# A change to a kernel

A Trainium2 kernel in raw Bass. Each change is traced through the code before it is run; then its result is given, and at the end why.

## The inputs

From the reference program:

~~~python
D_MODEL = 1024
BATCH = 1
SEQ = 256
DEPTH = 1
MEM_LEN = 256
EPS = 1e-6
S5_WIDTH = 512
S5_GROUP = 16
S5_GROUPS = S5_WIDTH // S5_GROUP
S5_STATE = 64
SGU_WIDTH = 1024
SGU_HEADS = 8
SGU_HEAD_DIM = SGU_WIDTH // SGU_HEADS
CHUNK = 128
XATTN_HEADS = 4
XATTN_HEAD_DIM = D_MODEL // XATTN_HEADS
D_FF = ((8 * D_MODEL // 3 + 255) // 256) * 256
OFF_U = S5_WIDTH
OFF_V = OFF_U + SGU_WIDTH
OFF_GA = OFF_V + SGU_WIDTH
OFF_GB = OFF_GA + D_MODEL
IN_COLS = OFF_GB + D_MODEL
DEPTH_2 = 2
HEAD_DIM = 64
NA_HEADS = 8
NA_WIDTH = NA_HEADS * HEAD_DIM
GRID_W = 64
NA_KH_MAX = 8
NA_KW = 16
NA_QCOLS = 16
NA_KCOLS = NA_QCOLS + NA_KW
SW_HEADS = 8
SW_KV_HEADS = 2
SW_GROUP = SW_HEADS // SW_KV_HEADS
SW_WIDTH = SW_HEADS * HEAD_DIM
SW_KV_WIDTH = SW_KV_HEADS * HEAD_DIM
SW_WINDOW = 128
SW_BLOCK = 128
ROT_DIM = HEAD_DIM // 4
ROPE_THETA = 500000.0
OFF_QNA = NA_WIDTH
OFF_KNA = 2 * NA_WIDTH
OFF_VNA = 3 * NA_WIDTH
OFF_QSW = OFF_VNA + SW_WIDTH
OFF_KSW = OFF_QSW + SW_KV_WIDTH
def setup_inputs(seed=0):
    out = dict(first_inputs(seed))
    for name, value in second_inputs(seed + 1).items():
        if name != "x":
            out[name + "_2"] = value
    return out
def setup_inputs(seed=0):
    import zlib
    import numpy as np
    out = dict(_drawn_inputs(seed))
    spreads = {}
    factors = {'mix_norm_g': 4.813,
     's5_lam_re': 64.0,
     's5_lam_im': 25.248,
     's5_log_step': 28.939,
     's5_b_re': 40.496,
     's5_b_im': 40.928,
     's5_c_re': 40.96,
     's5_c_im': 40.208,
     'sgu_ln_g': 8.0,
     'sgu_ln_b': 8.0,
     'sgu_bias': 7.67,
     'xattn_norm_g': 8.0,
     'mem_norm_g': 8.0,
     'ffn_norm_g': 4.039,
     'final_norm_g': 2.759,
     'emb_ln_g_2': 2.87,
     'emb_ln_b_2': 2.811,
     'b_gate_2': 8.0,
     'na_rpb_2': 8.0,
     'sw_sink_2': 8.0,
     'w_branch_na_2': 3.361,
     'w_branch_sw_2': 4.879,
     'w_out_2': 2.759}
    for name, (base, spread) in spreads.items():
        noise = np.random.default_rng([zlib.crc32(name.encode()), seed]).standard_normal(out[name].shape)
        drawn = base * np.exp(spread * noise) if base else spread * noise
        out[name] = __import__('jax').numpy.asarray(drawn.astype(out[name].dtype))
    for name, factor in factors.items():
        out[name] = (out[name] * factor).astype(out[name].dtype)
    return out
~~~

## The kernel

This version passes the check below. Parts that the changes do not touch are left out, as marked.

~~~python
from contextlib import ExitStack
import numpy as np
import concourse.bass as bass
from concourse import mybir
P = 128
TOK = 256
TB = TOK // P
D = 1024
KD = D // P
SLOTS = 7
CHUNK_F = 2048
BANKS = 8
# ... lines 13 to 22 left out
BLK = 2 * PAIRS
SPAN = 2
SCAN = TOK // SPAN
# ... lines 26 to 96 left out
def plan_units():
# ... lines 98 to 126 left out
    for m in range(2):
# ... lines 128 to 132 left out
        u += [(f"at{m}_s", 0), (f"at{m}_s", 1), (f"ga{m}", 3)]
        pair_units(u, f"at{m}", f"gb{m}", f"bna{m}")
# ... lines 135 to 165 left out
CHUNK_AT = {c: n for n, c in enumerate(CHUNKS)}
UNITS = plan_units()
SPLIT = split_plan()
# ... lines 169 to 178 left out
def build(nc, a, out):
    with ExitStack() as ctx:
        def sb(name, shape, dt=F32):
            return ctx.enter_context(nc.sbuf_tensor(name, shape, dt))
        def sem(name):
            return ctx.enter_context(nc.semaphore(name))
# ... lines 185 to 215 left out
        psum = ctx.enter_context(nc.psum_tensor("psum", [P, BANKS, BF], F32))
        with ExitStack() as early:
            def region(name, shape, dt=F32):
                return early.enter_context(nc.sbuf_tensor(name, shape, dt))
            sguT = region("sguT", [P, 8, P])
            big = region("big", [P, 16384])
            xT = region("xT", [P, KD, TOK])
            memT = region("memT", [P, KD, TOK])
# ... lines 224 to 230 left out
        with ExitStack() as dense:
            def operand(name, shape):
                return dense.enter_context(nc.sbuf_tensor(name, shape, F32R))
# ... lines 234 to 236 left out
            dense.enter_context(nc.sbuf_tensor("constants_stay_1", [P, 8192], F32))
# ... lines 238 to 246 left out
        mask = sb("mask", [P, TB, 8], F32R)
        sb("constants_stay_2", [P, 9216 - 2 * P - TB * 8])
        ysum = sb("ysum", [P, TB, D])
        w_h = sb("w_h", [P, SPLITS, CHUNK_F], F32R)
        h_h = sb("h_h", [P, TB, D], F32R)
        xe_h = sb("xe_h", [P, KD, P], F32R)
        xe_l = sb("xe_l", [P, KD, P], F32R)
        o_h = sb("o_h", [P, 2, BF], F32R)
        o_l = sb("o_l", [P, 2, BF], F32R)
        pick = sb("pick", [P, TB, P], F32R)
        pickT = sb("pickT", [P, TB, P], F32R)
        e_silu = sb("e_silu", [P, 2, 256])
        e_h = sb("e_h", [P, 2, 256])
        eT_h = sb("eT_h", [P, 2, 2, P], F32R)
        eT_l = sb("eT_l", [P, 2, 2, P], F32R)
        def view(region, lo, size, pat, **kw):
            return region[:, lo:lo + size].rearrange(pat, **kw)
        x_mem = view(big, 0, 2048, "p (b d) -> p b d", b=TB)
        n_mem = view(big, 2048, 2048, "p (b d) -> p b d", b=TB)
        states = view(big, 0, SCAN * 2 * BLK, "p (t r k) -> p t r k", r=2, k=BLK)
        raw_T = view(r_gb, 0, 2048, "p (k t) -> p k t", t=TOK)
        x_wide = view(r_v, 0, 256, "p (b m) -> p b m", b=TB)
        ln_v = view(r_k, 0, 2048, "p (a d) -> p a d", a=2)
        b_raw = view(r_zu, 0, 1024, "p (r k c) -> p r k c", r=2, k=BLK)
        pt = view(r_zu, 1024, 1024, "p (n k) -> p n k", k=BLK)
        b_tmp = view(r_v, 0, 1024, "p (r k c) -> p r k c", r=2, k=BLK)
        b_wide_f = [r_ga[:, :], big[:, 8192:10240]]
        b_wide = [w.rearrange("p (r k g c) -> p r k g c", r=2, k=BLK, g=2) for w in b_wide_f]
        bT = [w.rearrange("p (n m) -> p n m", m=P) for w in (r_v[:, :], big[:, 10240:12288])]
        cw = view(big, 12288, 2048, "p (r k m) -> p r k m", r=2, k=BLK)
        cw_lam = view(big, 14336, 2048, "p (r k m) -> p r k m", r=2, k=BLK)
        c_tmp = view(r_zu, 0, 1024, "p (k m) -> p k m", k=BLK)
        zuT = view(r_zu, 0, 2048, "p (k t) -> p k t", t=TOK)
        zv = view(r_zv, 0, 2048, "p (b d) -> p b d", b=TB)
        gaT = view(r_ga, 0, 2048, "p (k t) -> p k t", t=TOK)
        gbT = view(r_gb, 0, 2048, "p (k t) -> p k t", t=TOK)
        kT = view(r_k, 0, 2048, "p (k t) -> p k t", t=TOK)
        v_t = view(r_v, 0, 2048, "p (b d) -> p b d", b=TB)
# ... lines 285 to 290 stand in the diff
        att = [view(r_zv, 0, 1024, "p (n m) -> p n m", n=4),
               uT[:, :, :].rearrange("p a t -> p (a t)").rearrange("p (n m) -> p n m", n=4)]
        xq_h = wf_h[:, 2, :].rearrange("p (k t) -> p k t", t=TOK)
        xq_l = wf_l[:, 2, :].rearrange("p (k t) -> p k t", t=TOK)
        rrow = big[:, 8192:8448]
        rwide = big[:, 8448:8704].rearrange("p (b m) -> p b m", b=TB)
        z_t = view(big, 8192, 2048, "p (b d) -> p b d", b=TB)
        squares = big[:, 10240:11264]
        nabias = view(big, 7168, 4096, "p (h b m) -> p h b m", h=8, b=TB)
        bc = view(big, 11264, 4096, "p (n d) -> p n d", d=D)
        swmask = big[:, 15360:15872].rearrange("p (b m) -> p b m", b=TB)
        rope = big[:, 15872:15904].rearrange("p (b c f) -> p b c f", b=TB, c=2)
        wr = big[:, 15904:15968].rearrange("p (k e) -> p k e", e=8)
        before = big[:, 15968:16096]
        iota = big[:, 16096:16224]
        qk_t = view(r_gb, 0, 1536, "p (b d) -> p b d", b=TB)
        rtmp = view(r_zv, 0, 2048, "p (n b m) -> p n b m", n=8, b=TB)
        qnT = view(r_zu, 0, 1024, "p (k t) -> p k t", t=TOK)
        knT = view(r_zu, 1024, 1024, "p (k t) -> p k t", t=TOK)
        v_na = view(r_v, 0, 1024, "p (b d) -> p b d", b=TB)
        onT = view(r_v, 1024, 1024, "p (k t) -> p k t", t=TOK)
        qsT = view(r_k, 0, 1024, "p (k t) -> p k t", t=TOK)
        ksT = r_k[:, 1024:1280]
        v_sw = view(r_k, 1280, 256, "p (b d) -> p b d", b=TB)
        osT = view(r_zu, 0, 1024, "p (k t) -> p k t", t=TOK)
        slot_full = [sem(f"slot_full{i}") for i in range(SLOTS)]
        chunk_used = sem("chunk_used")
        bank_full = [sem(f"bank_full{i}") for i in range(BANKS)]
        bank_free = [sem(f"bank_free{i}") for i in range(BANKS)]
        loads = {n: sem("ld_" + n) for n in (
            "x0", "x1", "mem", "ident", "gains", "prm", "b", "lnv", "sgu", "sbias", "s5d", "cw", "bgate", "sink",
            "nab", "bc0", "ln1", "ln2", "consts")}
        dve_step = sem("dve_step")
        scan_step = sem("scan_step")
        var_ready = sem("var_ready")
        std_ready = sem("std_ready")
        square_ready = sem("square_ready")
        x_ready = sem("x_ready")
        rwide_ready = sem("rwide_ready")
        rrow_full = sem("rrow_full")
        gate_scaled = sem("gate_scaled")
        xn_ready = sem("xn_ready")
        xT_ready = sem("xT_ready")
        b_zeroed = sem("b_zeroed")
        memn_ready = sem("memn_ready")
        bwide_ready = sem("bwide_ready")
        angle_ready = sem("angle_ready")
# ... lines 338 to 343 stand in the diff
        m_ready = sem("m_ready")
        negm_ready = sem("negm_ready")
        exp_ready = sem("exp_ready")
        prob_ready = sem("prob_ready")
        g_full = sem("gate_full")
        u_full = sem("up_full")
        silu_ready = sem("silu_ready")
        hT_ready = sem("hT_ready")
        down_done = sem("down_done")
        xf_high = sem("xf_high")
        wf_high = sem("wf_high")
        wf_split = sem("wf_split")
        product_ready = sem("product_ready")
        wp_high = sem("wp_high")
        wp_split = sem("wp_split")
        m_split = sem("m_split")
        hf_high = sem("hf_high")
        acc_free = sem("acc_free")
        qk_roped = sem("qk_roped")
        bgate_halved = sem("bgate_halved")
        rexp_in = sem("rexp_in")
        rexp_out = sem("rexp_out")
        mask_ready = sem("mask_ready")
        xe_half_high = sem("xe_half_high")
        xe_half_low = sem("xe_half_low")
        gathered_half = sem("gathered_half")
        table_ready = sem("table_ready")
        pick_ready = sem("pick_ready")
        gathered = sem("gathered")
        w_high = sem("w_high")
        w_split = sem("w_split")
        w_used = sem("w_used")
        h_high = sem("h_high")
        h_split = sem("h_split")
        xe_high = sem("xe_high")
        xe_split = sem("xe_split")
        hT_high = sem("hT_high")
        hT_full = sem("hT_full")
# ... lines 382 to 394 left out
        def bank(u):
            return psum[:, UNIT_AT[u] % BANKS, :]
        def open_unit(pe, u):
            n = UNIT_AT[u]
            if n >= BANKS:
                pe.wait_ge(bank_free[n % BANKS], n // BANKS)
        def close_unit(last, u):
            last.then_inc(bank_full[UNIT_AT[u] % BANKS], 1)
        def take_unit(eng, u):
            n = UNIT_AT[u]
            eng.wait_ge(bank_full[n % BANKS], n // BANKS + 1)
        def free_unit(last, u):
            last.then_inc(bank_free[UNIT_AT[u] % BANKS], 1)
        def evacuated(eng, u):
            n = UNIT_AT[u]
            eng.wait_ge(bank_free[n % BANKS], n // BANKS + 1)
        def wp_slot(n):
            if n in BORROWED:
                return wf_h[:, 0, :], wf_l[:, 0, :]
            return wp_h[:, n % 2, :], wp_l[:, n % 2, :]
        def ff_bank(name, i):
            return (UNIT_AT[({"ffn": "t_in0", "dense": "t_in1"}[name], 0)] + 2 + i) % BANKS
        def acc_bank(name, b, c):
            return (UNIT_AT[({"ffn": "t_in0", "dense": "t_in1"}[name], 0)] + (6 if b else 0) + c) % BANKS
        def quarter(dst, u):
            return dst[:, 4 * (u % 2):4 * (u % 2) + 4, (u // 2) * P:(u // 2 + 1) * P]
        def in_fours(ap):
            return ap.rearrange("p (k t) -> p k t", k=4)
        def moe_parts(n, high, low):
            part, s = MOE_ORDER[n % MOE_CHUNKS]
            to = n % SPLITS
            if part == "down":
                return ring[:, n % SLOTS, :], high[:, to, :], low[:, to, :]
            half = part == "up"
            at = (n - half) % SLOTS
            both = ring[:, at:at + 2, :] if at + 1 < SLOTS else ring[:, ::-at, :]
            src = both[:, :, half * 1024:(half + 1) * 1024].rearrange("p a (k c) -> p a k c", k=4)
# ... lines 432 to 437 stand in the diff
        for name, heads in passes:
            head0[name] = n
            n += heads
        ff0 = {"ffn": 0, "dense": FF_STEPS, "moe": 2 * FF_STEPS}
        wf0 = {"ffn": 0, "dense": FF_CHUNKS}
        def sink_col(m, i):
            head = i // 2 + 4 * (i % 2)
            return sink[:, m, head:head + 1]
        block = ctx.enter_context(nc.Block())
        @block.sync
        def _(sp):
            for b in range(TB):
                sp.dma_start(h[:, b, :], a["x"][0, b * P:(b + 1) * P, :]).then_inc(loads[f"x{b}"], 16)
            for j in range(SLOTS):
                if j == 1:
                    sp.wait_ge(loads["x1"], 16)
                sp.dma_start(ring[:, j, :], a["stream"][j, :, :]).then_inc(slot_full[j], 16)
            with sp.Fori(1, MOE_C0 // SLOTS + 1) as r:
                for j in range(SLOTS):
                    sp.wait_ge(chunk_used, r * SLOTS - SLOTS + j + 1)
                    sp.dma_start(ring[:, j, :], a["stream"][bass.ds(r * SLOTS + j, 1), :, :]
                                 .rearrange("a p f -> (a p) f")).then_inc(slot_full[j], 16)
            def load_moe(p, n):
                sp.wait_ge(w_split, p * MOE_CHUNKS + MOE_FREED[n])
                j = n % SLOTS
                sp.dma_start(ring[:, j, :], a["stream"][bass.ds(p * MOE_CHUNKS + (MOE_C0 + n + SLOTS), 1), :, :]
                             .rearrange("a p f -> (a p) f")).then_inc(slot_full[j], 16)
            with sp.Fori(0, MOE_E - 1) as p:
                for n in range(MOE_CHUNKS):
                    load_moe(p, n)
            for n in range(MOE_CHUNKS - SLOTS):
                load_moe(MOE_E - 1, n)
            sp.wait_ge(table_ready, 1)
            n_over = sp.value_load(table[0:1, 1:2], min_val=0, max_val=OVER)
            with sp.If(n_over > 0):
                with sp.Fori(0, n_over) as p:
                    e = sp.value_load(table[0:1, bass.ds(p + 2, 1)], min_val=0, max_val=MOE_E - 1)
# ... lines 475 to 481 left out
        def _(pool):
# ... lines 483 to 493 left out
            def norm_load(m, which, used):
                pool.wait_ge(xn_ready, used)
                for n in range(2):
                    at = 3 + 4 * m + 2 * which + n
                    pool.dma_start(bc[:, 2 * which + n, :], a["bc"][at:at + 1, :].to_broadcast([P, D])
# ... lines 499 to 508 left out
        def _(pe):
# ... lines 510 to 517 left out
            def transposes(u0, src, n_units=4):
                for u in range(n_units):
                    open_unit(pe, (u0, u))
                    for j in range(2):
                        for b in range(TB):
                            last = nc.tensor.transpose(
                                bank((u0, u))[:, (2 * j + b) * P:(2 * j + b + 1) * P],
                                src[:, b, (2 * u + j) * P:(2 * u + j + 1) * P], ident[:, :])
                    close_unit(last, (u0, u))
            def block_transposes(u0, src, b):
                for half in range(2):
                    u = (u0, 2 * b + half)
                    open_unit(pe, u)
                    for k in range(4):
                        last = nc.tensor.transpose(bank(u)[:, k * P:(k + 1) * P],
                                                   src[:, b, (4 * half + k) * P:(4 * half + k + 1) * P], ident[:, :])
# ... lines 534 to 597 left out
            def split_b_block(unit, chunk, b, at, x_h=xf_h, x_l=xf_l, turned=None, filled=None):
                wh, wl = split_chunk(chunk)
                for k in range(KD):
# ... lines 601 to 604 left out
                    for i, (x, w) in enumerate(((x_h, wh), (x_h, wl), (x_l, wh))):
                        last = nc.tensor.matmul(bank(unit)[:, at * 256:(at + 1) * 256],
# ... lines 607 to 693 left out
            def pair_attention(name, q_of, k_of, v_of, turned, last_gate, gate_half, early):
                g0 = head0[name]
                for j in range(-1, PAIR_N + 1):
# ... lines 697 to 725 left out
                    if j == PAIR_N:
                        early()
# ... lines 728 to 839 left out
            for u0 in range(0, BLK // 2, 4):
# ... lines 841 to 845 left out
                for j in range(2):
                    for r in range(2):
                        for n in (1, 0):
                            for u in group:
# ... lines 850 to 852 left out
                                ch = uT[r0:r0 + 32, pair // 4, :]
                                earlier, later = ((ch[:, 0::2], ch[:, 1::2]) if blk < PAIRS else
                                                  (ch[:, ::-2], ch[:, 254::-2]))
                                last = nc.tensor.matmul(bank(("bu", u))[:, (2 * j + r) * SCAN:(2 * j + r + 1) * SCAN],
                                                        bT[n][r0:r0 + 32, r * 8 + blk // 4, :],
                                                        earlier if n else later, start=(n == 1), stop=(n == 0))
                                if j == r == 1 and n == 0:
                                    close_unit(last, ("bu", u))
            pe.wait_ge(cneg_ready, 1)
            open_unit(pe, ("kmat", 0))
            for d in range(2):
                for pair in range(PAIRS):
                    i, q = pair % 4, pair // 4
                    for r in range(2):
                        last = nc.tensor.matmul(bank(("kmat", 0))[32 * i:32 * i + 32, (4 * d + q) * 32:(4 * d + q + 1) * 32],
                                                b_wide[0][:, r, d * PAIRS + pair, :, :].rearrange("p g c -> p (g c)"),
                                                cw[:, r, d * PAIRS + pair, :], start=(r == 0), stop=(r == 1))
            close_unit(last, ("kmat", 0))
            for i in range(1, 4):
                form_a(("zu", i), ("k8", "w_in", 6 + i), xT)
            for i in range(4):
                form_a(("ga", i), ("k8", "w_in", 10 + i), xT)
            for i in range(4):
                form_a(("gb", i), ("k8", "w_in", 14 + i), xT)
            evacuated(pe, ("t_mem", 3))
            for i in range(4):
                form_a(("k", i), ("k8", "w_k", i), memT)
            for i in range(4):
                form_b(("v", i), ("k8", "w_v", i), memT)
            pe.wait_ge(zvn_ready, 1)
            pe.wait_ge(loads["sgu"], 16)
            pe.wait_ge(ones_ready, 1)
            for u in range(4):
                open_unit(pe, ("sgu", u))
                for j in range(2):
                    hd = 2 * u + j
                    for b in range(TB):
# ... lines 890 to 896 stand in the diff
                out = [[bank(("y", q))[32 * i:32 * i + 32, odd * SCAN:(odd + 1) * SCAN] for odd in range(2)]
                       for i in range(4)]
                for odd in range(2):
                    for i in range(4):
# ... lines 901 to 922 stand in the diff
            for i in range(3):
                form_a(("pb", i), ("k8", "w_proj_b", i), zuT)
            pe.wait_ge(yg_ready, 4)
            form_a4("glu", ("k4", "s5_w_glu", 0), ygT, 0)
            form_a(("pb", 3), ("k8", "w_proj_b", 3), zuT)
            pe.wait_ge(ya_ready, 2)
            for c in range(2):
                form_a4("pa", ("k4", "w_proj_a", c), yaT, 2 * c)
            first_b(("out", 0), ("k8", "w_out", 0), 0)
            turned_b("out", "t_xattn", xf_h, xf_l)
            evacuated(pe, ("t_xattn", 2))
            open_unit(pe, ("q", 0))
            close_unit(first_a(bank(("q", 0)), split_chunk(("k8", "w_q", 0)), xq_h, xq_l, "t_xattn", "out",
                               lambda last: release(last, ("k8", "w_q", 0))), ("q", 0))
            for i in (1, 2):
                split_a(("q", i), ("k8", "w_q", i), x_h=xq_h, x_l=xq_l)
            x_scores(0)
            x_scores(1)
            split_a(("q", 3), ("k8", "w_q", 3), x_h=xq_h, x_l=xq_l)
            x_transposes(0)
            x_scores(2)
            x_transposes(1)
            x_scores(3)
            x_values(0)
            x_values(1)
            x_transposes(2)
            x_transposes(3)
            x_values(2)
            x_values(3)
            turned_b("xo", "t_ffn", xq_h, xq_l)
            evacuated(pe, ("t_ffn", 2))
            ffn("ffn", UNIT_AT[("t_in0", 0)], True)
            for m in range(2):
                for b in range(TB):
                    pe.wait_ge(acc_free, 2 * m + b + 1)
                    pe.wait_ge(xn_ready, 1 + 4 * m + b)
                    block_transposes(f"t_in{m}", h, b)
# ... lines 960 to 985 left out
                def first_branch():
                    evacuated(pe, (f"at{m}_o", 3))
                    form_a4(f"bna{m}", ("k4", f"w_na_{m}", 0), onT, 0)
                evacuated(pe, (f"qk{m}", 3))
                pair_attention(f"at{m}",
# ... lines 991 to 997 left out
                evacuated(pe, (f"at{m}_o", PAIR_N - 1))
# ... lines 999 to 1162 left out
        def _(act):
            def load(dst, src, name):
                act.dma_start(dst, src).then_inc(loads[name], 16)
# ... lines 1166 to 1180 left out
            def copy_T_block(u0, dst, b):
                for u in (2 * b, 2 * b + 1):
                    take_unit(act, (u0, u))
                    free_unit(nc.scalar.activation(quarter(dst, u), in_fours(bank((u0, u))), ACT.Copy), (u0, u))
            def copy_T(u0, dst, gain=None):
                for u in range(4):
                    take_unit(act, (u0, u))
                    for j in range(2):
                        src = bank((u0, u))[:, j * TOK:(j + 1) * TOK]
                        k = 2 * u + j
                        if gain is None:
                            last = nc.scalar.activation(dst[:, k, :], src, ACT.Copy)
                        else:
                            last = nc.scalar.activation(dst[:, k, :], src, ACT.Identity,
                                                        scale=gains[:, gain, k:k + 1])
                    free_unit(last, (u0, u))
            def out_of(u, dst, func):
                take_unit(act, u)
                free_unit(nc.scalar.activation(dst, halves(bank(u)), func), u)
# ... lines 1200 to 1206 left out
            def x_turned(i):
                out_of(("x_t", i), probT[:, i % 2, :, :], ACT.Copy)
            def x_high(i):
                take_unit(act, ("x_o", i))
                nc.scalar.activation(xq_h[:, 2 * i:2 * i + 2, :], halves(bank(("x_o", i))), ACT.Copy).then_inc(xf_high, 1)
            def pair_attention(name, dst_of, sink_of, last_gate, gate_half):
                g0 = head0[name]
                for j in range(-1, PAIR_N + 1):
                    if j >= 1:
                        for hd in range(2):
                            u = (name + "_t", 2 * j - 2 + hd)
                            take_unit(act, u)
                            last = nc.scalar.activation(probT[:, hd, :, :], halves(bank(u)), ACT.Copy)
# ... lines 1220 to 1237 left out
                    if j >= 1:
                        u = (name + "_o", j - 1)
                        take_unit(act, u)
                        free_unit(nc.scalar.activation(dst_of(j - 1), bank(u)[:, 0:TOK], ACT.Copy, scale=0.5), u)
                    if 0 <= j < PAIR_N and j % 2 == 1:
                        wp_part()
            def wf_part(name, n):
                at = CHUNK_AT[ffn_chunks(name)[n]]
                act.wait_ge(slot_full[at % SLOTS], 16 * (at // SLOTS + 1))
                if n >= SPLITS:
                    act.wait_ge(chunk_used, at - SPLITS + 1)
                nc.scalar.activation(wf_h[:, n % SPLITS, :], ring[:, at % SLOTS, :], ACT.Copy).then_inc(wf_high, 1)
            def high_part(p, n):
# ... lines 1251 to 1254 left out
                src, high, _ = moe_parts(n, w_h, w_l)
                nc.scalar.activation(high, src, ACT.Copy).then_inc(w_high, 1)
            parts = [0]
            def wp_part():
                n = parts[0]
                parts[0] += 1
                at = CHUNK_AT[SPLIT[n][0]]
                act.wait_ge(slot_full[at % SLOTS], 16 * (at // SLOTS + 1))
# ... lines 1263 to 1266 left out
                nc.scalar.activation(wp_slot(n)[0], ring[:, at % SLOTS, :], ACT.Copy).then_inc(wp_high, 1)
            def merged_high(m0):
                for i in range(4):
                    act.wait_ge(m_ready, m0 + i + 1)
                    nc.scalar.activation(xf_h[:, 2 * i:2 * i + 2, :], gaT[:, 2 * i:2 * i + 2, :], ACT.Copy
                                         ).then_inc(xf_high, 1)
            def copy_turned(unit, dst, gain):
                take_unit(act, unit)
                for j in range(2):
                    k = 2 * unit[1] + j
                    last = nc.scalar.activation(dst[:, k, :], bank(unit)[:, j * TOK:(j + 1) * TOK], ACT.Identity,
                                                scale=gains[:, gain, k:k + 1])
                last.then_inc(xf_high, 1)
            def copy_xf_block(u0, b):
                for u in (2 * b, 2 * b + 1):
                    take_unit(act, (u0, u))
                    nc.scalar.activation(quarter(xf_h, u), in_fours(bank((u0, u))), ACT.Copy).then_inc(xf_high, 1)
            def ffn(name, raw=False):
                f0 = ff0[name]
                for n, (part, s) in enumerate(FF_ORDER):
                    if part == "gate":
                        if raw:
                            act.wait_ge(gate_scaled, s + 1)
                            src = silu[:, :]
                        else:
# ... lines 1292 to 1294 left out
                            src = psum[:, ff_bank(name, 2 * (s % 2)), :]
                        nc.scalar.activation(silu[:, :], src, ACT.Silu).then_inc(silu_ready, 1)
# ... lines 1297 to 1300 left out
                    if part == "up":
# ... lines 1302 to 1304 left out
                        nc.scalar.activation(hf_h[:, s % 2, :, :], halves(silu[:, :]), ACT.Copy).then_inc(hf_high, 1)
# ... lines 1306 to 1330 left out
            def move_xa(i):
                out_of(("xa", i), uT[:, 2 * i:2 * i + 2, :], ACT.Copy)
# ... lines 1333 to 1336 left out
            nc.scalar.activation(pt[:, 21, :], pt[:, 12, :], ACT.Sin, scale=0.5).then_inc(sin_ready, 1)
            std()
            move_zv(1)
            move_zv(2)
            load(bgate[:, :, :], a["b_gate"], "bgate")
            load(sink[:, :, :], a["sink"].rearrange("(o a) d -> o a d", o=1).to_broadcast([P, 2, 8]), "sink")
            move_zv(3)
            copy_T("t_mem", memT, 1)
            move_xa(0)
            for u in range(8):
                take_unit(act, ("t_b", u))
                n = 4 * (u % 4)
                last = nc.scalar.activation(bT[u // 4][:, n:n + 4, :],
                                            bank(("t_b", u)).rearrange("p (n m) -> p n m", m=P), ACT.Copy)
                free_unit(last, ("t_b", u))
            std()
            move_xa(1)
            def move_zu(i):
                out_of(("zu", i), zuT[:, 2 * i:2 * i + 2, :], ACT.Gelu_apprx_tanh)
            for u in range(0, BLK // 2, 2):
                if u == 8:
                    act.wait_ge(cneg_ready, 1)
                    move_zu(0)
                take_unit(act, ("bu", u))
                last = nc.scalar.activation(states[:, :, :, bu_block(u):bu_block(u) + 5:4].rearrange("p t r k -> p k r t"),
                                            bank(("bu", u)).rearrange("p (k r t) -> p k r t", k=2, r=2), ACT.Copy)
                free_unit(last, ("bu", u))
            take_unit(act, ("kmat", 0))
            last = nc.scalar.activation(kmat[:, :, :, :].rearrange("p d q m -> p (d q m)"),
                                        bank(("kmat", 0))[:, 0:256], ACT.Copy)
            free_unit(last, ("kmat", 0))
            act.dma_start(big[:, 8192:9216], a["sgu_bias"].to_broadcast([P, D])).then_inc(loads["sbias"], 16)
            for i in range(1, 4):
                move_zu(i)
            for i in range(4):
                out_of(("ga", i), gaT[:, 2 * i:2 * i + 2, :], ACT.Sigmoid)
            for i in range(4):
                out_of(("gb", i), gbT[:, 2 * i:2 * i + 2, :], ACT.Sigmoid)
# ... lines 1375 to 1382 stand in the diff
            for i in range(2):
                take_unit(act, ("glu", i))
                last = nc.scalar.activation(yaT[:, 2 * i:2 * i + 2, :], halves(bank(("glu", i))), ACT.Sigmoid)
                free_unit(last, ("glu", i))
            for _ in range(2):
                wp_part()
            merged_high(0)
            for u in range(3):
                wp_part()
                copy_turned(("t_xattn", u), xq_h, 2)
            wp_part()
            load_sqrt()
            copy_turned(("t_xattn", 3), xq_h, 2)
            for i in range(4):
                if i < 3:
                    wp_part()
                if i == 0:
                    std()
                if i == 3:
                    x_exp(0)
                    x_exp(1)
                out_of(("q", i), qT[:, 2 * i:2 * i + 2, :], ACT.Copy)
            x_turned(0)
            x_exp(2)
            x_turned(1)
            x_exp(3)
            x_high(0)
            x_turned(2)
            x_high(1)
            x_turned(3)
            x_high(2)
            x_high(3)
            wp_part()
            wf_part("ffn", 0)
            for u in range(2):
                wp_part()
                copy_turned(("t_ffn", u), xf_h, 3)
            wf_part("ffn", 1)
# ... lines 1421 to 1428 left out
            nc.scalar.activation(bgate[:, :, :], bgate[:, :, :], ACT.Copy, scale=0.5).then_inc(bgate_halved, 1)
            act.wait_ge(bgate_halved, 1)
            for m in range(2):
# ... lines 1432 to 1438 left out
                for i in range(2):
                    if i == 1:
                        wp_part()
                    out_of((f"projb{m}", i), v_na[:, :, i * 256:(i + 1) * 256], ACT.Copy)
                for i in range(2):
                    wp_part()
                    out_of((f"projb{m}", 2 + i), qk_t[:, :, i * 256:(i + 1) * 256], ACT.Copy)
# ... lines 1446 to 1448 left out
                nc.scalar.activation(qk_t[:, :, 512:640], halves(bank(u))[:, :, 0:128], ACT.Copy)
                last = nc.scalar.activation(v_sw, halves(bank(u))[:, :, 128:256], ACT.Copy)
                free_unit(last, u)
                for i in range(2):
# ... lines 1453 to 1455 left out
                    free_unit(nc.scalar.activation(qnT[:, 2 * i:2 * i + 2, :], halves(bank(u)), ACT.Copy,
                                                   scale=HSCALE), u)
                for i in range(2):
                    wp_part()
                    out_of((f"qk{m}", 2 + i), knT[:, 2 * i:2 * i + 2, :], ACT.Copy)
# ... lines 1461 to 1470 left out
                for u in range(3):
                    take_unit(act, (f"t_sw{m}", u))
                    if u < 2:
                        last = nc.scalar.activation(qsT[:, 2 * u:2 * u + 2, :], halves(bank((f"t_sw{m}", u))), ACT.Copy,
                                                    scale=HSCALE)
                    else:
                        last = nc.scalar.activation(ksT, bank((f"t_sw{m}", u))[:, 0:TOK], ACT.Copy)
# ... lines 1478 to 1486 left out
                pair_attention(f"at{m}", lambda j: (onT if j < 4 else osT)[:, j % 4, :],
# ... lines 1488 to 1509 left out
            def move_xe(n):
                act.wait_ge(gathered, n)
                nc.scalar.activation(xe_h[:, :, :].rearrange("p (b k) m -> p b (k m)", b=2), psum[:, 6:8, :],
                                     ACT.Copy).then_inc(xe_high, 1)
            def move_pickT(n):
                act.wait_ge(pickT_full, n)
                nc.scalar.activation(pickT[:, :, :], halves(psum[:, 2 + PICK_AT % 2, 0:TOK]), ACT.Copy).then_inc(pickT_ready, 1)
            def move_oe(n):
                act.wait_ge(oe_full, n)
                nc.scalar.activation(o_h[:, :, :], psum[:, 4:6, :], ACT.Copy).then_inc(oe_high, 1)
# ... lines 1520 to 1522 left out
            def move_h(p, s):
                act.wait_ge(hT_full, p * MOE_PER + (s + 1))
                nc.scalar.activation(eT_h[:, s % 2, :, :], halves(psum[:, 2 + s % 2, 0:256]),
                                     ACT.Copy).then_inc(hT_high, 1)
# ... lines 1527 to 1548 left out
            nc.scalar.activation(xe_h[:, 0:4, :].rearrange("p k m -> p (k m)"), psum[:, 6, :], ACT.Copy
                                 ).then_inc(xe_half_high, 1)
            act.wait_ge(gathered, 1)
            nc.scalar.activation(xe_h[:, 4:8, :].rearrange("p k m -> p (k m)"), psum[:, 7, :], ACT.Copy
# ... lines 1553 to 1560 left out
            for c in range(2):
                nc.scalar.activation(o_h[:, c, :], psum[:, 4 + c, :], ACT.Copy).then_inc(oe_half_high, 1)
# ... lines 1563 to 1570 left out
        def _(dve):
# ... lines 1572 to 1578 left out
            def stats(src, rms, eps, meanwhile=None, parts=(0, 1)):
                norms[0] += 1
                for b in range(TB):
                    for c in parts:
                        last = V.bn_stats(st[:, b, c, :], src[:, b, c * 512:(c + 1) * 512])
# ... lines 1584 to 1597 left out
            def block_stats(src, b, rms, eps, parts=(0, 1)):
                for c in parts:
                    last = V.bn_stats(st[:, b, c, :], src[:, b, c * 512:(c + 1) * 512])
# ... lines 1601 to 1621 left out
            def scaled(dst, src, ready):
                for b in range(TB):
                    last = V.tensor_scalar(dst[:, b, :], src[:, b, :], rstd[:, b:b + 1], None, ALU.mult)
# ... lines 1625 to 1658 left out
            def pair_attention(name, bias_of, sink_of):
                g0 = head0[name]
                for i in range(PAIR_N):
                    at = att[i % 2]
                    if i >= 2:
                        take_unit(dve, (name + "_t", 2 * i - 3))
                    for hd in range(2):
# ... lines 1666 to 1668 left out
                        for b in range(TB):
                            n = 2 * hd + b
                            last = V.tensor_tensor_reduce(at[:, n, :], bank(u)[:, b * 256:(b + 1) * 256],
# ... lines 1672 to 1684 left out
                    V.tensor_tensor(at, at, rs.unsqueeze(2).to_broadcast([P, 2 * TB, TOK]), ALU.mult
# ... lines 1686 to 1714 left out
            def wf_rest(name, n):
                at = CHUNK_AT[ffn_chunks(name)[n]]
                dve.wait_ge(wf_high, wf0[name] + n + 1)
                V.tensor_tensor(wf_l[:, n % SPLITS, :], ring[:, at % SLOTS, :], wf_h[:, n % SPLITS, :].bitcast(F32),
# ... lines 1719 to 1778 left out
            def exp_of(dst, src):
                link(V.tensor_scalar(row(X), row(src), -87.0, 88.0, ALU.max, ALU.min))
# ... lines 1781 to 1788 left out
                link(V.scalar_tensor_tensor(row(dst), row(H), 1.0, row(KI), ALU.add, ALU.mult))
# ... lines 1790 to 1853 left out
                    V.tensor_tensor(row(CRE), row(T1), row(T2), ALU.subtract)
                    link(V.tensor_tensor(row(CIM), row(CIM), row(MAG), ALU.add))
            V.memset(msq[:, :], 0.0).then_inc(bwide_ready, 1)
            dve.wait_ge(loads["cw"], 16)
            link(V.tensor_scalar(cw[:, 1], cw[:, 1], -1.0, None, ALU.mult))
            lam_re = row(ARE).unsqueeze(2).to_broadcast([P, BLK, 32])
            lam_im = row(AIM).unsqueeze(2).to_broadcast([P, BLK, 32])
            for r, (one, other, op) in enumerate(((0, 1, ALU.add), (1, 0, ALU.subtract))):
                V.tensor_tensor(cw_lam[:, r], cw[:, one], lam_re, ALU.mult)
                link(V.tensor_tensor(c_tmp, cw[:, other], lam_im, ALU.mult))
                link(V.tensor_tensor(cw_lam[:, r], cw_lam[:, r], c_tmp, op))
            V.memset(msq[:, :], 0.0).then_inc(cneg_ready, 1)
            evacuated(dve, ("zv", 3))
            dve.wait_ge(loads["lnv"], 16)
            layer_norm(zv, ln_v[:, 0, :], ln_v[:, 1, :], EPS).then_inc(zvn_ready, 1)
            for u in range(1, BLK // 2, 2):
                take_unit(dve, ("bu", u))
                last = V.tensor_copy(states[:, :, :, bu_block(u):bu_block(u) + 5:4].rearrange("p t r k -> p k r t"),
                                     bank(("bu", u)).rearrange("p (k r t) -> p k r t", k=2, r=2))
                free_unit(last, ("bu", u))
            evacuated(dve, ("bu", BLK // 2 - 1))
            evacuated(dve, ("bu", BLK // 2 - 2))
            ops = 3
            def scan_at(prev, cur, done):
                V.tensor_tensor(scan_t[:, 0:2, :, :], prev.to_broadcast([P, 2, 2, BLK]), lam_a[:, :, :, :],
                                ALU.mult).then_inc(scan_step, 1)
                dve.wait_ge(scan_step, done + 1)
                V.tensor_tensor(scan_t[:, 2], scan_t[:, 0], scan_t[:, 1, ::-1, :], ALU.add).then_inc(scan_step, 1)
                dve.wait_ge(scan_step, done + 2)
                cur = cur.rearrange("p a r k -> p (a r) k")
                V.tensor_tensor(cur, scan_t[:, 2], cur, ALU.add).then_inc(scan_step, 1)
                dve.wait_ge(scan_step, done + 3)
            per = 6
            turns = (SCAN - 1) // per
            with dve.Fori(0, turns) as t:
                for j in range(per):
                    scan_at(states[:, bass.ds(t * per + j, 1), :, :], states[:, bass.ds(t * per + (j + 1), 1), :, :],
                            t * (ops * per) + ops * j)
# ... lines 1892 to 1897 stand in the diff
                take_unit(dve, ("sgu", u))
                gate = bank(("sgu", u)).rearrange("p (j b m) -> p j b m", j=2, b=TB)
                link(V.tensor_tensor(gate, gate, sbias[:, 2 * u:2 * u + 2, :].unsqueeze(2).to_broadcast([P, 2, TB, P]),
                                     op=ALU.add))
                zs = zuT[:, 2 * u:2 * u + 2, :]
                last = V.tensor_tensor(zs, zs, halves(bank(("sgu", u))), ALU.mult)
                free_unit(last, ("sgu", u))
            dve.wait_ge(loads["s5d"], 16)
            for q in range(4):
                take_unit(dve, ("y", q))
                last = V.scalar_tensor_tensor(ygT[:, q, :].rearrange("p (j e) -> p j e", e=2),
                                              uT[:, q, :].rearrange("p (j e) -> p j e", e=2), s5d[:, q:q + 1],
                                              bank(("y", q))[:, 0:TOK].rearrange("p (e j) -> p j e", e=2),
                                              ALU.mult, ALU.add)
                free_unit(last, ("y", q))
            evacuated(dve, ("gb", 3))
            def times_pb(i):
                take_unit(dve, ("pb", i))
                gs = gbT[:, 2 * i:2 * i + 2, :]
                free_unit(V.tensor_tensor(gs, gs, halves(bank(("pb", i))), ALU.mult), ("pb", i))
            for i in range(3):
                times_pb(i)
            for i in range(2):
                evacuated(dve, ("glu", i))
                ys = yaT[:, 2 * i:2 * i + 2, :]
                V.tensor_tensor(ys, ys, ygT[:, 2 * i:2 * i + 2, :], ALU.mult).then_inc(ya_ready, 1)
            times_pb(3)
            for _ in range(2):
                wp_rest()
            for i in range(4):
                take_unit(dve, ("pa", i))
                gs = gaT[:, 2 * i:2 * i + 2, :]
                last = V.tensor_tensor(gs, gs, halves(bank(("pa", i))), ALU.mult)
                free_unit(last, ("pa", i))
                evacuated(dve, ("pa", i))
                V.tensor_tensor(gs, gs, gbT[:, 2 * i:2 * i + 2, :], ALU.add).then_inc(m_ready, 1)
                if i < 2:
# ... lines 1935 to 2008 left out
            for m in range(2):
# ... lines 2010 to 2029 left out
                pair_attention(f"at{m}", lambda i: nabias[:, i, :, :] if i < 8 else swmask,
# ... lines 2031 to 2083 left out
            def low_part(p, n):
                dve.wait_ge(w_high, p * MOE_CHUNKS + (n + 1))
                src, high, low = moe_parts(n, w_h, w_l)
                V.tensor_tensor(low, src, high.bitcast(F32), ALU.subtract).then_inc(w_split, 1)
# ... lines 2088 to 2277 left out
def layout(i):
# ... lines 2279 to 2296 left out
    def states(v):
# ... lines 2298 to 2301 left out
    for r, n in enumerate(("s5_c_re", "s5_c_im")):
        c = states(f[n][0].transpose(0, 1, 3, 2))
# ... lines 2304 to 2311 left out
    return {
# ... lines 2313 to 2316 left out
        "s5_prm": np.stack([states(f["s5_lam_re"][0]), states(f["s5_lam_im"][0]), states(step)], 1),
        "s5_b": np.stack([states(f["s5_b_re"][0]), states(f["s5_b_im"][0])], 1),
# ... lines 2319 to 2345 left out
~~~

## The check

Each version is built for the chip and then run in the instruction-level simulator with its race detector on. The run must end, and the outputs must be finite and agree with the reference within bounds. A version can fail by a data race, a semaphore race, a deadlock, NaN or inf, wrong values, a read of memory that it has not written, or a refusal by the build. The simulator fills memory that was never written with NaN and refuses most reads of bytes that still belong to an earlier tile.

## Change 1, to the kernel above

~~~diff
--- before.py
+++ after.py
@@ -285,6 +285,8 @@
         ygT = memT[:, 0:4, :]
         yaT = memT[:, 4:8, :]
         sbias = big[:, 8192:9216].rearrange("p (n m) -> p n m", m=P)
+        y_states = [[big[:, 10240:11264], big[:, 11264:12288]],
+                    [big[:, 9216:10240], memT[:, 4:8, :].rearrange("p k t -> p (k t)")]]
         prob = view(r_zv, 0, 1024, "p (n b m) -> p n b m", n=2, b=TB)
         probT = view(r_zv, 1024, 1024, "p (n b l) -> p n b l", n=2, b=TB)
         qT = zuT
@@ -338,6 +340,7 @@
         sin_ready = sem("sin_ready")
         zvn_ready = sem("zvn_ready")
         scan_done = sem("scan_done")
+        states_turned = [sem(f"states_turned{r}") for r in range(2)]
         cneg_ready = sem("cneg_ready")
         yg_ready = sem("yg_ready")
         ya_ready = sem("ya_ready")
@@ -432,6 +435,12 @@
             return (src,) + tuple(w[:, to, :].rearrange("p (k a c) -> p a k c", k=4, a=2) for w in (high, low))
         def halves(ap):
             return ap.rearrange("p (b c) -> p b c", b=2)
+        def by_time(q, r, lo, hi):
+            dst = y_states[q % 2][r].rearrange("p (d i t) -> p d i t", d=2, i=4)[:, :, :, lo:hi]
+            src = states[:, lo:hi, r, :].rearrange("p t (d q i) -> p q d i t", d=2, i=4)[:, q]
+            return dst, src
+        def y_state(q, r, d, i):
+            return y_states[q % 2][r].rearrange("p (d i t) -> p d i t", d=2, i=4)[:, d, i, :]
         passes = [("x", 4), ("at0", PAIR_N), ("at1", PAIR_N)]
         head0 = {}
         n = 0
@@ -890,7 +899,6 @@
                         last = nc.tensor.matmul(bank(("sgu", u))[:, j * TOK + b * P:j * TOK + (b + 1) * P],
                                                 zv[:, b, hd * P:(hd + 1) * P], sguT[:, hd, :], start=True, stop=True)
                 close_unit(last, ("sgu", u))
-            pe.wait_ge(scan_done, 1)
             evacuated(pe, ("kmat", 0))
             for q in range(4):
                 open_unit(pe, ("y", q))
@@ -901,22 +909,23 @@
                         rows = slice(32 * i, 32 * i + 32)
                         nc.tensor.matmul(out[i][odd], kmat[rows, odd, q, :], uT[rows, q, odd::2],
                                          start=(odd == 0), stop=False, skip_group_check=True)
-                for odd in range(2):
-                    for r in range(2):
+                for r in range(2):
+                    pe.wait_ge(states_turned[r], q + 1)
+                    for odd in range(2):
                         for i in range(4):
                             fwd, bwd = 4 * q + i, PAIRS + 4 * q + i
-                            same, at = (fwd, states[:, :, r, fwd]) if odd else (bwd, states[:, ::-1, r, bwd])
+                            same, at = (fwd, y_state(q, r, 0, i)) if odd else (bwd, y_state(q, r, 1, i)[:, ::-1])
                             nc.tensor.matmul(out[i][odd], cw[:, r, same, :], at, start=False, stop=False,
                                              skip_group_check=True)
                         for i in range(4):
                             fwd, bwd = 4 * q + i, PAIRS + 4 * q + i
                             if odd:
                                 last = nc.tensor.matmul(out[i][1][:, 0:SCAN - 1], cw_lam[:, r, bwd, :],
-                                                        states[:, SCAN - 2::-1, r, bwd], start=False,
+                                                        y_state(q, r, 1, i)[:, SCAN - 2::-1], start=False,
                                                         stop=(r == 1), skip_group_check=True)
                             else:
                                 last = nc.tensor.matmul(out[i][0][:, 1:SCAN], cw_lam[:, r, fwd, :],
-                                                        states[:, 0:SCAN - 1, r, fwd], start=False,
+                                                        y_state(q, r, 0, i)[:, 0:SCAN - 1], start=False,
                                                         stop=(r == 1), skip_group_check=True)
                 close_unit(last, ("y", q))
             evacuated(pe, ("sgu", 3))
@@ -1375,8 +1384,23 @@
             act.wait_ge(zvn_ready, 1)
             for i in range(4):
                 out_of(("k", i), kT[:, 2 * i:2 * i + 2, :], ACT.Copy)
+            def turn_states(q, r, lo, hi):
+                dst, src = by_time(q, r, lo, hi)
+                return nc.scalar.activation(dst, src, ACT.Copy)
+            early = 6 * 16
             for i in range(4):
+                if i == 3:
+                    act.wait_ge(scan_step, 3 * early)
+                    for r in range(2):
+                        turn_states(0, r, 0, early)
                 out_of(("v", i), v_t[:, :, i * 256:(i + 1) * 256], ACT.Copy)
+            act.wait_ge(scan_done, 1)
+            for r in range(2):
+                turn_states(0, r, early, SCAN).then_inc(states_turned[r], 1)
+            for q in range(1, 4):
+                if q >= 2:
+                    take_unit(act, ("y", q - 2))
+                turn_states(q, 0, 0, SCAN).then_inc(states_turned[0], 1)
             for q in range(4):
                 evacuated(act, ("y", q))
                 nc.scalar.activation(ygT[:, q, :], ygT[:, q, :], ACT.Gelu_apprx_tanh).then_inc(yg_ready, 1)
@@ -1892,6 +1916,12 @@
             for m in range(turns * per + 1, SCAN):
                 scan_at(states[:, m - 1:m, :, :], states[:, m:m + 1, :, :], ops * (m - 1))
             V.memset(msq[:, :], 0.0).then_inc(scan_done, 1)
+            evacuated(dve, ("v", 3))
+            for q in range(1, 4):
+                if q >= 2:
+                    take_unit(dve, ("y", q - 2))
+                dst, src = by_time(q, 1, 0, SCAN)
+                V.tensor_copy(dst, src).then_inc(states_turned[1], 1)
             evacuated(dve, ("zu", 3))
             dve.wait_ge(loads["sbias"], 16)
             for u in range(4):
~~~

### Trace

1. Hunks in order.
- Views: `y_states` adds four 1024-column buffers over `big[10240:11264]`, `big[11264:12288]`, `big[9216:10240]` and `memT[:, 4:8, :]`.
- Semaphores: `states_turned[0]` and `states_turned[1]` are new.
- Helpers: `by_time` pairs a buffer with a slice of `states`; `y_state` selects one row of 128 steps.
- PE, before y: `pe.wait_ge(scan_done, 1)` is removed.
- PE, y: the loops swap to r outside odd, with `pe.wait_ge(states_turned[r], q + 1)`; the moving operands come from the buffers.
- ACT: an early turn of q=0 for t 0..95 before `("v", 3)`, then the rest of q=0 for both r, then r=0 for q=1..3.
- DVE: after `scan_done`, r=1 for q=1..3, ahead of the sgu work.

2. Shapes. S5_GROUPS is 32. The `by_time` view takes `(d q i)` with d=2 and i=4, and `c_tmp` fills 1024 columns as BLK x 32, so BLK is 32 and PAIRS is 16. SCAN is 256 // 2 = 128. `states` covers 128*2*32 = 8192 columns, `big[0:8192]`. One turned buffer holds 2*4*128 = 1024 columns, which matches all four slices. For q=2, i=3 the old index was 11 forward and 27 backward; `(d q i)` gives 0*16+2*4+3 = 11 and 16+11 = 27. The operands agree, and each has three free dimensions in SBUF on ACT and DVE. Indexing is right.

3. Do the turned buffers in `big` overwrite live data? `big[10240:12288]` is `bT[1]`, read by the "bu" matmuls. ACT's first turn writes there after `act.wait_ge(scan_step, 3 * early)`, 288. DVE starts the scan only after `evacuated(dve, ("bu", BLK // 2 - 1))` and its neighbour, so every bu matmul has completed; matmuls finish in program order. `big[9216:10240]` is the second half of `b_wide[1]`, read by the t_b transposes whose banks ACT itself took earlier. `sbias` ends at 9216, and `cw` starts at 12288. No overlap is live here. Later loads into `nabias` or `bc` are issued in lines left out.

4. Does `memT[:, 4:8, :]` still serve the k and v matmuls? DVE writes it first for q=1, after `evacuated(dve, ("v", 3))`. The v3 bank was closed by PE after all k and v matmuls. ACT's later writes to `yaT` follow the glu units, which follow y3. That is ordered.

5. Are the early rows final? Step m of the scan ends at scan_step 3*m: m=1 gives 3, m=48 gives 144, m=96 gives 288. At 288 rows 0..96 are done, and the turn reads 0..95. DVE then writes rows 97..127 and reads from 96 on, so reader and writer have disjoint rows. The last step, m=127, reaches 381 and is followed by `scan_done`. Rows 96..127 are turned after `act.wait_ge(scan_done, 1)`.

6. Is buffer reuse ordered? Parity 0 is filled for q=0 and again for q=2; before the second fill both ACT and DVE do `take_unit(..., ("y", q - 2))`, which is y0 full, so PE has finished reading. For q=3 the same line takes y1. At q=1 parity 1 has no earlier turned reader. Reuse is guarded.

7. Could the added waits form a cycle? ACT's v3 waits for scan_step 288, which DVE supplies without needing v3. DVE needs v3 freed, and ACT does this before its `scan_done` wait. DVE q=2 needs y0, which needs counts of 1 on both semaphores; q=3 needs y1, which needs 2. PE issues the sgu matmuls before y. No cycle is visible in the printed lines, though the bank numbering in `plan_units` is left out.

8. Who increments each new semaphore? `states_turned[0]` gets four increments, all by ACT in its queue order: q=0,1,2,3. `states_turned[1]` gets one from ACT, `turn_states(0, r, early, SCAN).then_inc(states_turned[r], 1)` with r=1, and three from DVE, `V.tensor_copy(dst, src).then_inc(states_turned[1], 1)` for q=1,2,3. PE waits on it for q + 1.

9. Is ACT's q=0 increment ordered before DVE's q=1 increment? DVE's path to the q=1 copy is: the scan, `scan_done`, `evacuated(dve, ("v", 3))`, copy. ACT's path is: v3 out, `act.wait_ge(scan_done, 1)`, turn r=0, turn r=1. The v3 wait orders DVE after ACT's v3 copy, which precedes ACT's two remaining turns. At q=1 the guard `if q >= 2` is false, so no y unit is taken. Nothing makes DVE wait for ACT's (0, 1) turn. The two engines run in parallel: the Trainium skill's big-picture page says engines synchronize only through semaphores.

10. What does PE see? At q=0, r=1 it waits for `states_turned[1] >= 1`. If DVE's q=1 copy lands first, the count is 1 while ACT has not yet finished rows 96..127 of `y_states[0][1]`. The r=0 wait before it only covers ACT's (0, 0) turn, which precedes (0, 1). PE could then read `big[11264:12288]` while ACT writes it. So the wait for 1 can be met by either increment.

11. How close are the two? After `scan_done` ACT does two turns of 256 elements; DVE does one copy of 1024 elements. By the Trainium skill's VectorE cost table, DVE's is about 58 + 1024 cycles at 0.96 GHz in 1x mode, roughly 1.1 us; ACT's two are about 2*(224 + 256) cycles at 1.2 GHz, roughly 0.8 us. The likely timeline may have ACT first, yet the order is a matter of timing only, and no increment-to-wait edge fixes it. A checker of semaphore ordering meets this regardless of which arrives first.

12. Later counts. The wait for 2 at q=1 needs both the ACT one and DVE's first, because DVE's second needs y0, which PE closes after its waits for 1. Given y0 closed on the wrong increment, DVE's q=2 increment could even precede ACT's.

13. Removed wait. `scan_done` also covered the cw and cw_lam writes; ACT's increment on `states_turned[0]` follows its own `scan_done` wait, so the order is kept transitively.

14. Weighing. The layout, overlays and reuse close. The open place is `states_turned[1]`, raised by two unordered engines, with PE's wait for 1 unable to tell which buffer is ready. This is a semaphore race on every schedule; the data race on `y_states[0][1]` is its consequence. The forecast is that the check stops with a semaphore race.

Verdict before the run: it fails with a semaphore race (chance of passing: 6 in 100).

### Result

The version failed with a semaphore race.

~~~text
SemaphoreRace: PE (I-1911) waits for semaphore $162 states_turned1 >= 1, which can be met by DVE (I-13343) (incremented it to 1) and also by Activation (I-11050) (incremented it to 2): on hardware the wait may pass after either.
~~~

## Trying a fix

Steps 9 and 10 found it: PE's `states_turned1 >= 1` was met by DVE's q=1 copy (to 1), with Activation's q=0 turn second (to 2). The repair here orders DVE's first increment after Activation's; one DVE wait does so and keeps the split of work.

~~~diff
--- before.py
+++ after.py
@@ -1918,4 +1918,5 @@
             V.memset(msq[:, :], 0.0).then_inc(scan_done, 1)
             evacuated(dve, ("v", 3))
+            dve.wait_ge(states_turned[1], 1)
             for q in range(1, 4):
                 if q >= 2:
~~~

Before DVE's q=1 copy only ACT can raise `states_turned[1]`, so the new wait puts all three DVE increments after ACT's and PE's count of 1 means q=0 is ready. ACT's turn needs only `scan_done` and earlier work, so no cycle arises. The remaining risk is a left-out load into `big[9216:12288]` or `big[0:8192]` whose guard does not cover the new readers and buffers. That makes a pass likely but not certain. Chance of passing: 80 in 100.

The patched version passed the check.

The pass confirms that the added wait removes the race and brings no deadlock. The patched version was not run on a chip. The patch cures the fault. It gives up the overlap of VectorE's q=1 copy with Activation's last q=0 turns. Another place is Activation's late (0, 1) turn, which VectorE could do itself. The forecast's risk was a guess at left-out loads.

## Why change 1 failed

A wait for a count may be met wrongly by an increment that is ordered neither after that wait nor after the increments that it means to count. DVE's q=1 increment was ordered after neither. Before the change `pe.wait_ge(scan_done, 1)` protected these lines: `scan_done` has one printed increment, by VectorE, and PE read `states` itself.

A chip can be harmed (not run): the Trainium skill's big-picture page says that engines synchronize only through semaphores, so PE could read rows 96 to 127 of `y_states[0][1]` before Activation writes them.

The trace in hindsight. Steps 8 to 10 decided it. The result settles the doubt about which producer arrives first: DVE did in this run.

Step 11 is false in "roughly 1.1 us" and "1x mode": the Trainium skill's VectorE page lists an fp32 SBUF `tensor_copy` at 2x, and the outermost size 2 is even, so its table gives 58 + 512 = 570 cycles, about 0.59 us against 0.8 us. These are estimates, not timings.

Step 12 is false in its ground for "needs both the ACT one and DVE's first": two VectorE increments can make 2 once y0 closes early, as its next sentence concedes.

Steps 3 and 7 leaned partly on left-out lines. The data race of step 10 is a consequence of this fault and is absent from the patched version.

To carry over. When two engines raise one counting semaphore, list its increments by engine. For each wait, check that every increment it does not mean to count is ordered after the wait or after the increments it does mean to count.
